# A change to a kernel

A Trainium2 kernel in raw Bass. Each change is traced through the code before it is run; then its result is given, and at the end why.

## The inputs

From the reference program:

~~~python
D_MODEL = 1024
BATCH = 1
SEQ = 256
DEPTH = 2
HEAD_DIM = 64
GROUP_W = D_MODEL // 4
MIX_W = 4 * GROUP_W
DIFF_HEADS = GROUP_W // HEAD_DIM
DIFF_QK_DIM = HEAD_DIM // 2
CONV_W = GROUP_W
CONV_KERNEL = 31
GMLP_HEADS = GROUP_W // HEAD_DIM
GMLP_W = GROUP_W
CHUNK = 128
FOX_HEADS = GROUP_W // HEAD_DIM
FOX_W = GROUP_W
D_FF = ((8 * D_MODEL // 3 + 127) // 128) * 128
Q_BLOCK = 128
N_MOD = 9
EPS = 1e-6
NEG_INF = -1e30
DIFF_Q0 = 0
DIFF_K0 = DIFF_Q0 + DIFF_HEADS * 2 * DIFF_QK_DIM
DIFF_V0 = DIFF_K0 + DIFF_HEADS * 2 * DIFF_QK_DIM
CONV0 = DIFF_V0 + DIFF_HEADS * HEAD_DIM
GMLP0 = CONV0 + 2 * CONV_W
FOX_Q0 = GMLP0 + 2 * GMLP_W
FOX_K0 = FOX_Q0 + FOX_W
FOX_V0 = FOX_K0 + FOX_W
FOX_F0 = FOX_V0 + FOX_W
IN_COLS = FOX_F0 + FOX_HEADS
DIL_GROUPS = ((128, 1), (512, 4), (2048, 16))
HEADS_PER_DIL_GROUP = 4
N_HEADS_A = HEADS_PER_DIL_GROUP * len(DIL_GROUPS)
N_HEADS_B = 6
N_HEADS_C = 6
N_HEADS = N_HEADS_A + N_HEADS_B + N_HEADS_C
MIX_WIDTH = N_HEADS * HEAD_DIM
def setup_inputs(seed=0):
    out = dict(first_inputs(seed))
    for name, value in second_inputs(seed + 1).items():
        if name != "x":
            out[name + "_2"] = value
    return out
def setup_inputs(seed=0):
    import zlib
    import numpy as np
    out = dict(_drawn_inputs(seed))
    spreads = {}
    factors = {'diff_qk_g': 7.763,
     'diff_out_g': 5.028,
     'conv_b': 7.022,
     'conv_norm_g': 5.49,
     'conv_norm_b': 8.0,
     'gmlp_norm_g': 8.0,
     'gmlp_norm_b': 8.0,
     'gmlp_bs': 3.074,
     'fox_qk_g': 8.0}
    for name, (base, spread) in spreads.items():
        noise = np.random.default_rng([zlib.crc32(name.encode()), seed]).standard_normal(out[name].shape)
        drawn = base * np.exp(spread * noise) if base else spread * noise
        out[name] = jnp.asarray(drawn.astype(out[name].dtype))
    for name, factor in factors.items():
        out[name] = (out[name] * factor).astype(out[name].dtype)
    return out
~~~

## The kernel

This version passes the check below. Parts that the changes do not touch are left out, as marked.

~~~python
from contextlib import ExitStack, contextmanager
import math
import numpy as np
import concourse.bass as bass
from concourse import mybir
F32 = mybir.dt.float32
F32R = mybir.dt.float32r
ALU = mybir.AluOpType
ACT = mybir.ActivationFunctionType
AX = mybir.AxisListType
P = 128
D = 1024
S = 256
L = 2
KT = D // P
# ... lines 16 to 28 left out
R_ADA_B, R_NORM_G, R_CONV_B, R_CONV_G, R_CONV_NB = 0, 72, 96, 98, 100
# ... lines 30 to 33 left out
O_BS = O_WST + 512
# ... lines 35 to 40 left out
    at, parts = {}, []
    def put(name, a):
        at[name] = sum(p.shape[1] for p in parts)
# ... lines 44 to 61 left out
        for half in (0, 8):
# ... lines 63 to 75 left out
    before = (k < q).astype(np.float32)
    before = np.concatenate([before[:P, :], before[P:, P:]], axis=1)
# ... lines 78 to 94 left out
        self.totals, self.bodies, self.marks = {}, {}, {}
# ... lines 96 to 99 left out
        self.e, self.own, self.plan, self.old = e, own, plan, old
        self.part, self.layer = "pre", None
# ... lines 102 to 111 left out
        self.layer = None
# ... lines 113 to 116 left out
    def step(self, mark=None, sem=None, by=1):
        s = sem or self.own
        k = s.name
        self.count[k] = self.count.get(k, 0) + by
        if mark:
            self.plan.marks[mark] = (s, self.part, self.count[k], self.loop)
        return by
    def _value(self, s, part, local, loop, back=0):
# ... lines 125 to 151 left out
    def freed(self, phase, i, before=False):
# ... lines 153 to 161 left out
    def at(self, mark=None, back=0):
        if mark is None:
            return self._value(self.own, self.part, self.count.get(self.own.name, 0), self.loop)
        if not self.old.marks:
            return 1
        s, part, local, loop = self.old.marks[mark]
        return self._value(s, part, local, loop, back)
# ... lines 169 to 178 left out
        self.plan.bodies[name] = max(n, self.plan.bodies.get(name, 0))
# ... lines 180 to 190 left out
FF_PARTS = ((0, 6), (6, 6), (12, 5), (17, 5))
DN_PARTS = ((0, 8), (8, 8), (16, 8), (24, 8))
# ... lines 193 to 202 left out
Z_UNITS = (("ca", (0, 1), 768, False), ("cg", (2, 3), 1024, False), ("dq", (4,), 0, False), ("dk", (5,), 256, False),
# ... lines 204 to 210 left out
def split_slot(phase, i):
    return (SPLIT_START[phase] + i) % 2
def k_tiles(phase, i):
    if phase in ("f1out", "f2out"):
        return FF_PARTS[i % 4]
    if phase == "dn":
        return DN_PARTS[i % 4]
    if phase[0] == "z" and i < 4:
        return 4 * (i % 2), 4
    return 0, 8
def halves(phase, i):
    n = k_tiles(phase, i)[1]
    return (0, (n + 1) // 2), ((n + 1) // 2, n // 2)
# ... lines 224 to 227 left out
        self.name, self.kind, self.maps, self.out_tile, self.half = name, kind, maps, out_tile, half
# ... lines 229 to 244 left out
    last = {}
# ... lines 246 to 250 left out
        before = last.get((kind, i))
        last[kind, i] = frees
# ... lines 253 to 274 left out
def build(nc, dram, out, at, old):
    plan = Plan()
    with ExitStack() as ctx:
        def sb(name, *shape, dtype=F32):
            return ctx.enter_context(nc.sbuf_tensor(name, [P, *shape], dtype))
        def sem(name):
            return ctx.enter_context(nc.semaphore(name))
        bank = ctx.enter_context(nc.psum_tensor("bank", [P, 8, 512], F32))
        ring = sb("ring", RING, 8, 256)
# ... lines 284 to 291 stand in the diff
        mod = sb("mod", MOD_TILES)
        der = sb("der", 64)
        cond = sb("cond", KT)
        norm2 = sb("norm2", 40)
        stat = sb("stat", 4, 16)
        small = sb("small", 64)
        arena = sb("arena", ARENA)
# ... lines 299 to 339 left out
        o2 = view(18432, KT, S)
        merged = view(9216, KT, S)
        up2 = rounded("up2", 0, 32, 2, S)
        tile2, turned2 = view(20480, SLOTS, SCW), view(20480 + SLOTS * SCW, SLOTS, SCW)
        raw, rot_tmp = view(20480, 2, 2 * S), view(20480 + 4 * S, 2, 2 * S)
        result, result_rows = view(0, KT, S), view(KT * S, 2, D)
# ... lines 346 to 351 stand in the diff
        weights_used = sem("weights_used")
        silu_done, relu_done = sem("silu_done"), sem("relu_done")
# ... lines 354 to 361 left out
        def done_by(mark):
            return {"turned": tensor_done, "arg": tensor_done, "out": tensor_done, "copied": scalar_done,
                    "max": vector_done, "sp": vector_done, "argm": vector_done}[mark.split()[0]]
# ... lines 365 to 371 left out
        def _(sp):
# ... lines 373 to 392 left out
            def ffn(s, w_in, w_out, layer, n0):
# ... lines 394 to 403 left out
                with eng.turns(s + "out", 2) as t:
                    for i in range(8):
# ... lines 406 to 411 left out
                        k0, nk = FF_PARTS[i % 4]
# ... lines 413 to 423 left out
            with eng.layers("two") as layer:
# ... lines 425 to 438 left out
                with eng.turns("dn", 2) as t:
                    for i in range(8):
                        k0, nk = DN_PARTS[i % 4]
                        fill("dn", i, nk,
                             chunk(dram["w_down_2"], layer, k0, nk, bass.ds(t * 512 + (i // 4) * 256, 256)))
            for t in range(2):
                sp.wait_ge(scalar_done, eng.at(f"result {t}"))
# ... lines 446 to 449 left out
        def _(pool):
# ... lines 451 to 456 left out
            def split(phase, i):
                r, q = slot_of(phase, i), split_slot(phase, i)
                for half, done in enumerate((weights_split, weights_free[r])):
                    k0, n = halves(phase, i)[half]
                    ks = slice(half * 4, half * 4 + n)
                    pool.wait_ge(weights_rounded, eng.split_chunk(phase, i) * 2 + half + 1)
# ... lines 463 to 490 left out
        def _(pe):
            eng = Engine(pe, tensor_done, plan, old)
            mm = pe.matmul
            for slot in weights_free:
                pe.sem_inc(slot, 1)
            pe.sem_inc(weights_used, eng.step(None, weights_used, 4))
            def turn(dst, src, mark=None):
                n = src.shape[0]
                i = pe.transpose(dst, src, ident[0:n, 0:n])
                if mark:
                    i.then_inc(tensor_done, eng.step(mark))
            def terms(out, w, w_lo, x, x_lo, token_major, start, stop):
                for i, (a, b) in enumerate(((w, x), (w, x_lo), (w_lo, x))):
                    if token_major:
                        a, b = b, a
                    last = mm(out, a, b, start=start and i == 0, stop=stop and i == 2)
                return last
            def half_ready(phase, i, half):
                if half == 0:
                    pe.wait_ge(weights_split, eng.split_chunk(phase, i) + 1)
                else:
                    pe.wait_ge(weights_free[slot_of(phase, i)], eng.freed(phase, i))
# ... lines 513 to 549 stand in the diff
                                             False, kx == 0, kx == total - 1)
                            if c == 1:
                                last.then_inc(weights_used, eng.step(f"used {phase} {i}" if half else
                                                                     f"half used {phase} {i}", weights_used))
                            elif half and i == chunks[-1]:
                                last.then_inc(tensor_done, eng.step(done))
            def plain_product(phase, chunks, x, outs, done, parts=((0, KT),), free=()):
                total = sum(n for _, n in parts)
                for i, (k0, nk) in zip(chunks, parts):
                    s = slot_of(phase, i)
                    for c in range(2):
                        if i == chunks[0]:
                            for by, mark, back in free[c:c + 1]:
                                pe.wait_ge(by, eng.at(mark, back))
                        if c == 0:
                            pe.wait_ge(weights_in[s], eng.arrived(phase, i))
                        for k in range(nk):
                            last = mm(outs[c], ring[:, s, k, c * P:(c + 1) * P], x[:, k0 + k, :],
                                      start=(k0 + k == 0), stop=(k0 + k == total - 1))
                        if c == 1:
                            last.then_inc(weights_free[s], 1)
# ... lines 571 to 578 stand in the diff
                for j in range(4):
                    last = mm(bank[:, 7, bass.ds(col + j, 1)], ada_acc[:, slot, j * P:(j + 1) * P], ones[:, 0:1],
                              start=True, stop=True)
                last.then_inc(ada_reduced, 1)
            pe.wait_ge(tables_in, 32)
            turn(bank[:, 4, 0:KT], rows_c[0:KT], "c turned")
            pe.wait_ge(x_in, 16)
            for k in range(KT):
# ... lines 587 to 601 left out
            def ffn(s, n0):
                with eng.turns(s + "in", PAIRS // 2) as t:
                    for j in range(2):
                        for r in range(2):
                            b = bank[:, 2 * j + r].rearrange("p (c s) -> p c s", c=2)
                            product(s + "in", (2 * j + r,), (b[:, 0], b[:, 1]),
                                    first=None if j or r else s,
                                    free=((vector_done, f"{s} mult {j}" if r else f"{s} gated {j}", 1),))
                        if s == "f1":
                            ada_reduce(n0 + t * 2 + j, j, t * 8 + 16 + 4 * j)
                for r in range(2):
                    b = bank[:, r].rearrange("p (c s) -> p c s", c=2)
                    product(s + "in", (2 * PAIRS - 2 + r,), (b[:, 0], b[:, 1]),
                            free=((vector_done, f"{s} mult 0" if r else f"{s} gated 0", 0),))
# ... lines 616 to 626 left out
            def scores(hd, q, k):
                for m, (qi, ki, _, _) in enumerate(hd.maps):
                    sbk, free = hd.sb[m]
                    if free:
                        pe.wait_ge(vector_done, eng.at(free))
# ... lines 632 to 643 left out
            def turned(hd, q, k, tile):
                if hd.kind == "stick":
                    (qi, ki, _, _), (pb, free) = hd.maps[0], hd.pb[0]
                    if free:
                        pe.wait_ge(done_by(free), eng.at(free))
# ... lines 649 to 658 left out
                for m in range(len(hd.pb)):
                    pb, free = hd.pb[m]
# ... lines 661 to 689 left out
            with eng.layers("one") as layer:
# ... lines 691 to 697 left out
                def z_unit(i):
                    name, chunks, _, tm = Z_UNITS[i]
                    b = bank[:, i % 4].rearrange("p (c s) -> p c s", c=2)
                    product("z", chunks, (b[:, 0], b[:, 1]), token_major=tm,
                            first="z" if i == 0 else None,
                            free=(z_free[name],) if name in z_free else ())
# ... lines 704 to 759 left out
                for i in range(4):
                    plain_product("o", (i,), mix, (bank[:, 2 * (i % 2), 0:S], bank[:, 2 * (i % 2) + 1, 0:S]), f"o {i}",
                                  free=((vector_done, f"h o {2 * i - 4}", 0), (vector_done, f"h o {2 * i - 3}", 0))
# ... lines 763 to 765 left out
            with eng.layers("two") as layer:
                norm_sum("z2")
                def z2_unit(i):
                    name, chunks, _, tm = Z2_UNITS[i]
                    b = bank[:, i % 4] if i < 18 else bank[:, i % 2]
                    b = b.rearrange("p (c s) -> p c s", c=2)
                    free = ()
                    if 4 <= i:
                        free = ((scalar_done, f"z2 out {i - 4 if i < 18 else i - 2}", 0),)
                    product("z2", chunks, (b[:, 0], b[:, 1]), token_major=tm, free=free,
                            first="z2" if i == 0 else None)
# ... lines 777 to 822 left out
                with eng.turns("up", 4) as t:
                    for i in range(4):
                        b = bank[:, i].rearrange("p (c s) -> p c s", c=2)
                        product("up", (i,), (b[:, 0], b[:, 1]), first=None if i else "up",
                                free=((vector_done, f"up split {i}", 1),))
# ... lines 828 to 835 left out
            for t in range(2):
                for k in range(KT):
                    pe.wait_ge(vector_done, eng.at(f"normed k final {k}"))
# ... lines 839 to 843 left out
        def _(act):
# ... lines 845 to 855 left out
            f(cond[:], bank[:, 4, 0:KT], ACT.Silu).then_inc(scalar_done, eng.step("cond"))
# ... lines 857 to 887 left out
            def round_chunk(phase, i):
                r, q = slot_of(phase, i), split_slot(phase, i)
                act.wait_ge(weights_in[r], eng.arrived(phase, i))
                for half, (k0, n) in enumerate(halves(phase, i)):
                    act.wait_ge(weights_used, eng.split_chunk(phase, i) * 2 + half + 1)
                    f(w_hi[:, q, half * 4:half * 4 + n], ring[:, r, k0:k0 + n], ACT.Copy).then_inc(weights_rounded, 1)
# ... lines 894 to 898 left out
                act.preload_act_table_set(name)
            ln_exp = "natural_log_exp_and_others"
# ... lines 901 to 909 stand in the diff
                    act.wait_ge(vector_done, eng.at(f"normed k {n} {k}"))
                    if shift is None:
                        i = f(hn[:, k, :], normed[:, k % 2], ACT.Copy)
                    else:
                        i = f(hn[:, k, :], normed[:, k % 2], ACT.Identity, bias=mod[:, shift + k:shift + k + 1])
                    i.then_inc(scalar_done, eng.step(f"hi {n} {k}"))
            def ffn(s):
                functions("silu_and_others")
                with eng.turns(s + "in", PAIRS // 2) as t:
                    for j in range(2):
                        act.wait_ge(weights_used, eng.at(f"used {s}in {2 * j}"))
# ... lines 921 to 927 left out
                act.wait_ge(weights_used, eng.at(f"used {s}in {2 * PAIRS - 2}"))
# ... lines 929 to 937 left out
            def squares(name, b, j, i):
                round_to("z", i + 1)
                act.wait_ge(weights_used, eng.at(f"used z {i}"))
                f(qs[:, j], bank[:, b], ACT.Square).then_inc(scalar_done, eng.step(f"{name} squares"))
            def group_rstd(name, b, j, width, after=None):
# ... lines 943 to 945 left out
                f(rr[:, j], bank[:, b], ACT.Ln, bias=eps, scale=1.0 / width).then_inc(scalar_done, eng.step())
                act.wait_ge(scalar_done, eng.at())
                f(rr[:, j], rr[:, j], ACT.Exp, scale=-0.5).then_inc(scalar_done, eng.step(f"{name} rstd"))
            def exps(hd, tile):
                st = stat[:, hd.u % 4]
                if hd.kind == "stick":
# ... lines 952 to 955 left out
                    f(t, bank[:, hd.sb[0][0], 0:SCW], ACT.Abs).then_inc(scalar_done, eng.step())
                    act.wait_ge(scalar_done, eng.at())
                    f(t, t, ACT.Exp, scale=-1.0).then_inc(scalar_done, eng.step())
                    act.wait_ge(scalar_done, eng.at())
                    f(t, t, ACT.Ln, bias=ones[:, 0:1]).then_inc(scalar_done, eng.step(f"ln {hd.name}"))
                    return
                act.wait_ge(vector_done, eng.at(f"neg {hd.name}"))
                scale = 32 ** -0.5 if hd.kind == "diff" else 1.0
# ... lines 964 to 994 left out
            with eng.layers("one"):
# ... lines 996 to 1048 left out
                def between(i):
# ... lines 1050 to 1062 left out
                    if i == 8:
# ... lines 1064 to 1066 left out
                        for j in range(2):
                            f(mix[:, 2 + j, :], cd[:, j, :], ACT.Silu,
                              bias=par[:, R_CONV_NB + j:R_CONV_NB + j + 1],
                              scale=par[:, R_CONV_G + j:R_CONV_G + j + 1]) \
# ... lines 1071 to 1076 left out
            with eng.layers("two"):
# ... lines 1078 to 1080 left out
                for i in range(18):
                    chunks = Z2_UNITS[i][1]
# ... lines 1083 to 1085 left out
                    if i in (5, 11):
                        if i == 5:
                            for a in range(2):
                                f(q2[:, 4 * i:4 * i + 4, :].rearrange("p (t a) s -> p t a s", a=2)[:, :, a],
                                  b.rearrange("p (t s) -> p t s", t=2), ACT.Identity,
                                  scale=tab("in64_eighth", 1, a)) \
# ... lines 1092 to 1095 left out
                    elif i < 12:
# ... lines 1097 to 1101 left out
                        f(raw[:, j], b, ACT.Copy).then_inc(scalar_done, eng.step(f"z2 out {i}"))
                    else:
                        c = 256 * (i - 12)
                        f(v2[:, :, c:c + 256], b.rearrange("p (t s) -> p t s", t=2), ACT.Copy) \
                            .then_inc(scalar_done, eng.step(f"z2 out {i}"))
                def gate_copy(i):
                    round_to("z2", min(Z2_UNITS[i][1][-1] + 1, TWO["z2"] - 1))
                    act.wait_ge(weights_used, eng.at(f"used z2 {Z2_UNITS[i][1][-1]}"))
                    c = 2 * (i - 18)
                    f(gates[:, c:c + 2, :], bank[:, i % 2].rearrange("p (t s) -> p t s", t=2), ACT.Copy) \
                        .then_inc(scalar_done, eng.step(f"z2 out {i}"))
# ... lines 1113 to 1128 left out
                def up_turn(t, last):
                    for i in range(4):
                        act.wait_ge(weights_used, eng.at(f"used up {i}"))
                        if i < 2:
                            act.wait_ge(vector_done, eng.at(f"up squared {i + 2}", 1))
                        else:
                            act.wait_ge(vector_done, eng.at(f"up squared {i - 2}"))
                        f(act_tmp[:, i % 2], bank[:, i], ACT.Relu) \
                            .then_inc(relu_done, eng.step(None if last else f"up relu {i}", relu_done))
# ... lines 1138 to 1143 left out
                        act.wait_ge(vector_done, eng.at(f"up squared {i}"))
                        f(up2[:, bass.ds(t * 8 + 2 * i, 2), 0, :] if not last else up2[:, 24 + 2 * i:26 + 2 * i, 0, :],
                          bank[:, i].rearrange("p (c s) -> p c s", c=2), ACT.Copy) \
                            .then_inc(relu_done, eng.step(None if last else f"up hi {i}", relu_done))
# ... lines 1148 to 1152 left out
            norm("final")
            for t in range(2):
                for j in range(2):
                    act.wait_ge(tensor_done, eng.at(f"result turned {t} {j}"))
                    f(result_rows[:, t, 512 * j:512 * (j + 1)],
                      bank[:, 2 * t + j], ACT.Copy).then_inc(scalar_done, eng.step(f"result {t}" if j else None))
# ... lines 1159 to 1161 left out
        def _(dve):
            eng = Engine(dve, vector_done, plan, old)
            tt, ts, stt = dve.tensor_tensor, dve.tensor_scalar, dve.scalar_tensor_tensor
            def col(t, i):
                return t[:, i:i + 1]
            def ada_sum(j, n, half, n0=None):
                if n0 is None:
                    dve.wait_ge(first_ada_in[j], half * 16 + 16)
                else:
                    dve.wait_ge(ada_in[j], half * 16 + 16)
                part = bank[:, 5 + j]
                ts(part, ada[:, j, 0], col(cond, 0), None, ALU.mult).then_inc(vector_done, eng.step())
                for k in range(1, KT - 1):
                    dve.wait_ge(vector_done, eng.at())
                    stt(part, ada[:, j, k], col(cond, k), part, ALU.mult, ALU.add) \
                        .then_inc(vector_done, eng.step())
                dve.wait_ge(vector_done, eng.at())
                if n0 is not None or n >= 2:
# ... lines 1180 to 1197 stand in the diff
            dve.wait_ge(tensor_done, eng.at("rows turned"))
            for l in range(L):
                dve.tensor_copy(par_all[:, l, 0:N_ROWS], bank[:, 5, l * P:l * P + N_ROWS])
# ... lines 1201 to 1204 left out
            for l in range(L):
                dve.wait_ge(tensor_done, eng.at(f"ws turned {l}"))
# ... lines 1207 to 1211 left out
            def scale_norm(n, gains, shift=None):
                dve.wait_ge(vector_done, eng.at())
                dve.wait_ge(scalar_done, eng.at(f"rstd {n}"))
                for k in range(KT + 1):
# ... lines 1216 to 1222 stand in the diff
                        dve.wait_ge(scalar_done, eng.at(f"hi {n} {k - 1}"))
                        if shift is None:
                            i = tt(hn_lo[:, k - 1, :], normed[:, (k - 1) % 2], hn[:, k - 1, :], ALU.subtract)
                        else:
# ... lines 1227 to 1233 stand in the diff
            def ffn(s, gate_at, n0, half0):
                with eng.turns(s + "in", PAIRS // 2) as t:
                    for j in range(2):
                        if s == "f1":
                            ada_sum(j, n0 + t * 2 + j, half0 + t, n0)
                        dve.wait_ge(silu_done, eng.at(f"{s} silu {j}"))
                        dve.wait_ge(weights_used, eng.at(f"used {s}in {2 * j + 1}"))
# ... lines 1241 to 1247 left out
                dve.wait_ge(weights_used, eng.at(f"used {s}in {2 * PAIRS - 1}"))
# ... lines 1249 to 1252 left out
                if s == "f1":
                    dve.wait_ge(ada_reduced, n0 + 10)
                    tt(mod[:, 16:56], bank[:, 7, 16:56], par[:, 16:56], ALU.add).then_inc(vector_done, eng.step())
# ... lines 1256 to 1260 left out
                with eng.turns(s + "out", 2) as t:
                    for j in range(2):
                        if s == "f1":
                            ada_sum(j, n0 + t * 2 + 10 + j, half0 + t + PAIRS // 2, n0)
# ... lines 1265 to 1270 stand in the diff
                                dve.wait_ge(weights_used, eng.at(f"used {s}out {4 * j + 3}"))
                            k = t * 4 + 2 * j + c
# ... lines 1273 to 1279 stand in the diff
                    t, sp_ = tile[:, hd.tp[0][0]], tile[:, hd.tp[1][0]]
                    if hd.tp[1][1]:
                        dve.wait_ge(tensor_done, eng.at(hd.tp[1][1]))
                    dve.wait_ge(scalar_done, eng.at(f"ln {hd.name}"))
                    stt(sp_, bank[:, hd.sb[0][0], 0:SCW], 0.0, t, ALU.max, ALU.add) \
# ... lines 1285 to 1288 left out
                for m, (_, _, _, mask) in enumerate(hd.maps):
                    dve.wait_ge(tensor_done, eng.at(f"scores {hd.name} {m}"))
                    dve.sem_inc(passed[1], 1)
                    for j, (c0, c1) in enumerate(((0, P), (P, SCW))):
                        dve.tensor_tensor_reduce(
                            out=tile[:, hd.tp[m][0], c0:c1], in0=bank[:, hd.sb[m][0], c0:c1],
                            in1=tab(mask, c1 - c0, c0), scale=1.0, scalar=-3e38, op0=ALU.add, op1=ALU.max,
# ... lines 1296 to 1306 left out
            def scaling(hd, tile):
# ... lines 1308 to 1315 left out
                if n == 3:
                    dve.tensor_reduce(st[:, 8:10], st[:, 10:16].rearrange("p (m j) -> p j m", j=2),
                                      AX.X, ALU.add).then_inc(vector_done, eng.step())
# ... lines 1319 to 1360 left out
            def attention(heads, tile, dst, filler):
                for i in range(len(heads) + STEPS_AFTER):
                    if i < len(heads):
                        maxima(heads[i], tile)
                    for j, hd in enumerate(heads):
# ... lines 1366 to 1371 left out
            with eng.layers("one") as layer:
# ... lines 1373 to 1375 left out
                dve.tensor_copy(small[:, 6:8], const[:, bass.ds(layer * 2 + at["lam_init"], 2)]) \
                    .then_inc(vector_done, eng.step("layer params"))
                dve.wait_ge(ada_reduced, n0)
                tt(mod[:, 0:16], bank[:, 7, 0:16], par[:, 0:16], ALU.add).then_inc(vector_done, eng.step())
                dve.wait_ge(vector_done, eng.at())
# ... lines 1381 to 1387 stand in the diff
                dve.wait_ge(vector_done, eng.at())
                gated_scale(8, 32, R_NORM_G + 8).then_inc(vector_done, eng.step())
# ... lines 1390 to 1397 left out
                dve.tensor_reduce(small[:, 8:9], small[:, 40:44], AX.X, ALU.add).then_inc(vector_done, eng.step())
# ... lines 1399 to 1402 left out
                dve.tensor_reduce(small[:, 0:2], ft[:, 2, 0:64].rearrange("p (a c) -> p a c", a=2), AX.X, ALU.add) \
# ... lines 1404 to 1410 left out
                def scale_q(name, b, j, dst, gain, maps):
                    dve.wait_ge(scalar_done, eng.at(f"{name} rstd"))
# ... lines 1413 to 1418 left out
                dve.wait_ge(weights_used, eng.at("used z 1"))
# ... lines 1420 to 1443 left out
                dve.tensor_tensor_scan(ft[:, 2, :], ones[:, 0:1].to_broadcast([P, S]), ft[:, 1, :], 0.0,
                                         ALU.mult, ALU.add).then_inc(vector_done, eng.step())
# ... lines 1446 to 1459 left out
                dve.wait_ge(scalar_done, eng.at("gate rstd"))
# ... lines 1461 to 1465 left out
                for k, op in ((0, ALU.mult), (1, ALU.add)):
                    i = tt(vg[:], vg[:], gain[:, k:k + 1].to_broadcast([P, 2, 256]), op)
                    i.then_inc(vector_done, eng.step("gate normed" if k else None))
                    if not k:
                        dve.wait_ge(vector_done, eng.at())
                for j in range(4):
# ... lines 1472 to 1475 left out
                    bias = par[r, O_BS + (j // 2) * P:O_BS + (j // 2 + 1) * P].rearrange("p (o t) -> p o t", o=1)
                    tt(dst, b, bias.to_broadcast([64, 2, P]), ALU.add).then_inc(vector_done, eng.step())
# ... lines 1478 to 1480 left out
                def between(i):
                    if i == 5:
                        dve.wait_ge(tensor_done, eng.at("conv mean"))
                        for j in range(2):
                            stt(cd[:, j, :], bank[:, 0, 0:S], -1.0 / 256, cv[:, j, :], ALU.mult, ALU.add) \
                                .then_inc(vector_done, eng.step("conv centred" if j else None))
                    if i == 7:
                        dve.wait_ge(scalar_done, eng.at("conv rstd"))
                        for j in range(2):
                            tt(cd[:, j, :], cd[:, j, :], rstd[:], ALU.mult) \
                                .then_inc(vector_done, eng.step("conv normed" if j else None))
                    if i == 9:
                        dve.wait_ge(scalar_done, eng.at("od rstd"))
                        for j in range(2):
                            stt(mix[:, j, :], od[:, j, :], col(der, 38), rr[:, 0, j * S:(j + 1) * S],
                                ALU.mult, ALU.mult).then_inc(vector_done, eng.step("od normed" if j else None))
                attention(HEADS_ONE, tile1,
                          lambda hd: od[:, hd.out_tile, :] if hd.kind == "diff" else mix[:, 6 + hd.out_tile, :],
                          between)
# ... lines 1500 to 1512 stand in the diff
                ffn("f2", 64, n0, half0)
            with eng.layers("two") as layer:
                dve.wait_ge(vector_done, eng.at())
# ... lines 1516 to 1521 stand in the diff
                sinb = tab("sin", S).rearrange("p (o s) -> p o s", o=1).to_broadcast([P, 2, S])
                for i in [x for x in range(12) if x not in (5, 11)]:
# ... lines 1524 to 1528 left out
                    half = i % 6 == 4
                    n = 1 if half else 2
# ... lines 1531 to 1533 left out
                    if i < 6:
                        tt(a[:, 0:n], a[:, 0:n], b[:, 0:n], ALU.add).then_inc(vector_done, eng.step())
                        if half:
# ... lines 1537 to 1542 left out
                    else:
                        k0 = 2 * (i - 6)
                        if half:
                            dve.tensor_copy(k2[:, k0 + 1, :], src[:, 1]).then_inc(vector_done, eng.step())
# ... lines 1547 to 1550 left out
                for i in range(4):
# ... lines 1552 to 1555 left out
                    for br in range(3):
# ... lines 1557 to 1562 left out
                        if br:
                            tt(dst, dst, t, ALU.add) \
                                .then_inc(vector_done, eng.step(f"merged {i}" if br == 2 else None))
                            dve.wait_ge(vector_done, eng.at())
# ... lines 1567 to 1579 stand in the diff
                    for i in range(4):
                        dve.wait_ge(relu_done, eng.at(f"up relu {i}"))
                        tt(bank[:, i], act_tmp[:, i % 2], bank[:, i], ALU.mult) \
                            .then_inc(vector_done, eng.step(f"up squared {i}"))
                        dve.wait_ge(relu_done, eng.at(f"up hi {i}"))
                        two = bass.ds(t * 8 + 2 * i, 2)
                        tt(up2[:, two, 1, :], bank[:, i].rearrange("p (c s) -> p c s", c=2), up2[:, two, 0, :],
                           ALU.subtract).then_inc(vector_done, eng.step(f"up split {i}"))
# ... lines 1588 to 1593 stand in the diff
                                dve.wait_ge(weights_used, eng.at(f"used dn {4 * j + 3}"))
# ... lines 1595 to 1602 stand in the diff
    return plan
def kernel(**inputs):
    import concourse.bacc as bacc
    from concourse.bass_utils import run_bass_kernel_spmd
    table, at = constant_tables()
    arrays = {name: np.ascontiguousarray(inputs[name]) for name in IN_NAMES}
    arrays["constants"] = table
    def program(old):
# ... lines 1611 to 1613 left out
        out = nc.dram_tensor("out_0", (1, S, D), F32, kind="ExternalOutput").ap()
# ... lines 1615 to 1619 left out
~~~

## The check

Each version is built for the chip and then run in the instruction-level simulator with its race detector on. The run must end, and the outputs must be finite and agree with the reference within bounds. A version can fail by a data race, a semaphore race, a deadlock, NaN or inf, wrong values, a read of memory that it has not written, or a refusal by the build. The simulator fills memory that was never written with NaN and refuses most reads of bytes that still belong to an earlier tile. The race detector takes semaphore waits and drains, with what follows from them, as order. Queue order serves between TensorE's matmuls and transposes, except in the row-tile case below; on another engine it does not order a compute instruction's write after an earlier compute instruction's read, whatever the distance. It also counts as data races, when nothing orders them, two engines on one PSUM bank and 32-partition quadrant, reads included; two matmuls from different row tiles of one tiling mode into one bank and quadrant; and two Pool instructions in which different Q7 cores both read or both write the same 16 partitions, the cores being counted from each operand's start partition. A wait on an engine's compute instruction covers its earlier compute instructions. Most reads of SBUF or PSUM bytes last written under another tensor's name are refused, padding included.

## Change 1, to the kernel above

~~~diff
--- before.py
+++ after.py
@@ -284,8 +284,7 @@
         w_hi, w_lo = sb("w_hi", 2, 8, 256, dtype=F32R), sb("w_lo", 2, 8, 256, dtype=F32R)
         h = sb("h", KT, S)
         hn, hn_lo = sb("hn", KT, S, dtype=F32R), sb("hn_lo", KT, S, dtype=F32R)
-        normed = sb("normed", 2, S)
-        square_sum = sb("square_sum", S)
+        square, square_sum = sb("square", S), sb("square_sum", S)
         rstd = sb("rstd", S)
         n_const = dram["constants"].shape[1]
         const = sb("const", n_const)
@@ -346,6 +345,8 @@
         def tab(name, n=P, off=0):
             return const[:, at[name] + off:at[name] + off + n]
         ident, ones = tab("ident"), tab("ones")
+        norm_total, norm_rstd = bank[:, 4, 0:S], bank[:, 4, S:2 * S]
+        normed = bank[:, 5].rearrange("p (a s) -> p a s", a=2)
         eps = tab("eps", 1)
         tensor_done, scalar_done = sem("tensor_done"), sem("scalar_done")
         vector_done, pool_done = sem("vector_done"), sem("pool_done")
@@ -513,37 +514,37 @@
             def product(phase, chunks, outs, token_major=False, free=(), first=None):
                 for by, mark, back in free:
                     pe.wait_ge(by, eng.at(mark, back))
-                for c in range(2):
-                    ws, xs = (slice(0, 256), slice(c * P, (c + 1) * P)) if token_major \
+                def cols(c):
+                    return (slice(0, 256), slice(c * P, (c + 1) * P)) if token_major \
                         else (slice(c * P, (c + 1) * P), slice(0, S))
-                    for i in chunks:
-                        q = split_slot(phase, i)
-                        for half, (k0, n) in enumerate(halves(phase, i)):
-                            if c == 0:
-                                half_ready(phase, i, half)
-                            for k in range(n):
-                                kx, kw = k_tiles(phase, i)[0] + k0 + k, half * 4 + k
-                                if first and c == 0:
-                                    pe.wait_ge(vector_done, eng.at(f"split {first} {kx}"))
-                                last = terms(outs[c], w_hi[:, q, kw, ws], w_lo[:, q, kw, ws], hn[:, kx, xs],
-                                             hn_lo[:, kx, xs], token_major, kx == 0, kx == KT - 1)
-                            if c == 1:
-                                last.then_inc(weights_used, eng.step(f"used {phase} {i}" if half else
-                                                                     f"half used {phase} {i}", weights_used))
+                for i in chunks:
+                    q = split_slot(phase, i)
+                    for half, (k0, n) in enumerate(halves(phase, i)):
+                        half_ready(phase, i, half)
+                        steps = [(c, k) for k in range(n) for c in range(2)] if first \
+                            else [(c, k) for c in range(2) for k in range(n)]
+                        for c, k in steps:
+                            ws, xs = cols(c)
+                            kx, kw = k_tiles(phase, i)[0] + k0 + k, half * 4 + k
+                            if first and c == 0:
+                                pe.wait_ge(vector_done, eng.at(f"split {first} {kx}"))
+                            last = terms(outs[c], w_hi[:, q, kw, ws], w_lo[:, q, kw, ws], hn[:, kx, xs],
+                                         hn_lo[:, kx, xs], token_major, kx == 0 and c == 0, kx == KT - 1 and c == 1)
+                        last.then_inc(weights_used, eng.step(f"used {phase} {i}" if half else
+                                                             f"half used {phase} {i}", weights_used))
             def out_product(phase, chunks, x, outs, done, free, last_x):
                 total = sum(k_tiles(phase, i)[1] for i in chunks)
                 for i in chunks:
                     q = split_slot(phase, i)
                     if i == chunks[-1]:
                         pe.wait_ge(vector_done, eng.at(last_x))
-                    for c in range(2):
-                        if i == chunks[0]:
-                            for by, mark, back in free[c:c + 1]:
-                                pe.wait_ge(by, eng.at(mark, back))
-                        ws = slice(c * P, (c + 1) * P)
-                        for half, (k0, n) in enumerate(halves(phase, i)):
-                            if c == 0:
-                                half_ready(phase, i, half)
+                    for half, (k0, n) in enumerate(halves(phase, i)):
+                        half_ready(phase, i, half)
+                        for c in range(2):
+                            if i == chunks[0] and half == 0:
+                                for by, mark, back in free[c:c + 1]:
+                                    pe.wait_ge(by, eng.at(mark, back))
+                            ws = slice(c * P, (c + 1) * P)
                             for k in range(n):
                                 kx, kw = k_tiles(phase, i)[0] + k0 + k, half * 4 + k
                                 last = terms(outs[c], w_hi[:, q, kw, ws], w_lo[:, q, kw, ws], x[:, kx, 0], x[:, kx, 1],
@@ -571,8 +572,10 @@
                         elif i == chunks[-1]:
                             last.then_inc(tensor_done, eng.step(done))
             def norm_sum(n):
+                pe.wait_ge(vector_done, eng.at("layer params" if n == "f1" else f"seven {n}"))
+                mm(norm_total, ones, square_sum[:], start=True, stop=False)
                 pe.wait_ge(vector_done, eng.at("layer params" if n == "f1" else f"h {n}"))
-                mm(bank[:, 4, 0:S], ones, square_sum[:], start=True, stop=True) \
+                mm(norm_total, ones, square[:], start=False, stop=True) \
                     .then_inc(tensor_done, eng.step(f"sum {n}"))
             def ada_reduce(n, slot, col):
                 pe.wait_ge(ada_summed, n + 1)
@@ -901,9 +904,9 @@
             def norm(n, shift=None):
                 functions(ln_exp)
                 act.wait_ge(tensor_done, eng.at(f"sum {n}"))
-                f(rstd[:], bank[:, 4, 0:S], ACT.Ln, bias=eps, scale=1.0 / D).then_inc(scalar_done, eng.step())
+                f(rstd[:], norm_total, ACT.Ln, bias=eps, scale=1.0 / D).then_inc(scalar_done, eng.step())
                 act.wait_ge(scalar_done, eng.at())
-                f(rstd[:], rstd[:], ACT.Exp, scale=-0.5).then_inc(scalar_done, eng.step(f"rstd {n}"))
+                f(norm_rstd, rstd[:], ACT.Exp, scale=-0.5).then_inc(scalar_done, eng.step(f"rstd {n}"))
                 if n == "final":
                     return
                 for k in range(KT):
@@ -1180,18 +1183,23 @@
                     dve.wait_ge(ada_reduced, n - 1)
                 stt(ada_acc[:, j], ada[:, j, KT - 1], col(cond, KT - 1), part, ALU.mult, ALU.add) \
                     .then_inc(ada_summed, 1)
-            def add_square(hk, mark):
-                dve.wait_ge(vector_done, eng.at())
-                tt(normed[:, 0], hk, hk, ALU.mult).then_inc(vector_done, eng.step())
-                dve.wait_ge(vector_done, eng.at())
-                tt(square_sum[:], square_sum[:], normed[:, 0], ALU.add).then_inc(vector_done, eng.step(mark))
+            def add_last_square(mark=None):
+                dve.wait_ge(vector_done, eng.at())
+                tt(square_sum[:], square_sum[:], square[:], ALU.add).then_inc(vector_done, eng.step(mark))
+            def take_square(hk, mark):
+                dve.wait_ge(vector_done, eng.at())
+                tt(square[:], hk, hk, ALU.mult).then_inc(vector_done, eng.step(mark))
+            def no_squares():
+                dve.memset(square[:], 0.0).then_inc(vector_done, eng.step())
+                dve.memset(square_sum[:], 0.0).then_inc(vector_done, eng.step())
             for k in range(4):
                 dve.wait_ge(tensor_done, eng.at(f"x turned {k}"))
                 dve.tensor_copy(h[:, 2 * k:2 * k + 2, :].rearrange("p k s -> p (k s)"), bank[:, k]) \
                     .then_inc(vector_done, eng.step("x" if k == 3 else None))
-            dve.memset(square_sum[:], 0.0).then_inc(vector_done, eng.step())
+            no_squares()
             for k in range(KT):
-                add_square(h[:, k, :], None)
+                add_last_square()
+                take_square(h[:, k, :], None)
             dve.wait_ge(scalar_done, eng.at("cond"))
             for n in range(ADA_PRE):
                 ada_sum(n % 2, n, n // 2)
@@ -1216,7 +1224,7 @@
                     if k < KT:
                         if k >= 2 and n != "final":
                             dve.wait_ge(vector_done, eng.at())
-                        stt(result[:, k] if n == "final" else normed[:, k % 2], h[:, k, :], gains(k), rstd[:],
+                        stt(result[:, k] if n == "final" else normed[:, k % 2], h[:, k, :], gains(k), norm_rstd,
                             ALU.mult, ALU.mult) \
                             .then_inc(vector_done, eng.step(f"normed k {n} {k}"))
                     if k and n != "final":
@@ -1227,7 +1235,7 @@
                             i = stt(hn_lo[:, k - 1, :], normed[:, (k - 1) % 2], col(mod, shift + k - 1),
                                     hn[:, k - 1, :], ALU.add, ALU.subtract)
                         i.then_inc(vector_done, eng.step(f"split {n} {k - 1}"))
-                dve.memset(square_sum[:], 0.0).then_inc(vector_done, eng.step())
+                no_squares()
             def gated_scale(dst, scale_at, gain_at):
                 return stt(der[:, dst:dst + 8], mod[:, scale_at:scale_at + 8], 1.0,
                            par[:, gain_at:gain_at + 8], ALU.add, ALU.mult)
@@ -1265,6 +1273,7 @@
                         else:
                             ada_sum(j, n0 + t * 2 + ADA_REST + j, half0 + t + ADA_REST // 2, n0)
                         for c in range(2):
+                            add_last_square(f"{s} added {j} {c}")
                             if c == 0:
                                 dve.wait_ge(tensor_done, eng.at(f"{s} out {j}"))
                             else:
@@ -1273,7 +1282,7 @@
                             hk = h[:, bass.ds(k, 1), :].rearrange("p o s -> p (o s)")
                             stt(hk, bank[:, out_bank(j, c), 0:S], der[:, bass.ds(k + 24, 1)], hk,
                                 ALU.mult, ALU.add).then_inc(vector_done, eng.step(f"{s} h {j} {c}"))
-                            add_square(hk, f"{s} squares {j} {c}")
+                            take_square(hk, f"{s} squares {j} {c}")
             def maxima(hd, tile):
                 st = stat[:, hd.u % 4]
                 if hd.kind == "stick":
@@ -1381,7 +1390,7 @@
                 gated_scale(0, 8, R_NORM_G).then_inc(vector_done, eng.step())
                 scale_norm("f1", lambda k: col(der, k), 0)
                 ffn("f1", 16, n0, half0)
-                plan.marks["h z"] = plan.marks["f1 squares 1 1"]
+                plan.marks["seven z"], plan.marks["h z"] = plan.marks["f1 added 1 1"], plan.marks["f1 squares 1 1"]
                 dve.wait_ge(ada_reduced, n0 + ADA_REST)
                 dve.wait_ge(vector_done, eng.at())
                 tt(mod[:, 56:72], bank[:, 7, 56:72], par[:, 56:72], ALU.add).then_inc(vector_done, eng.step())
@@ -1500,13 +1509,14 @@
                 for i in range(4):
                     for c in range(2):
                         k = 2 * i + c
+                        add_last_square("seven f2" if k == KT - 1 else None)
                         if c == 0:
                             dve.wait_ge(tensor_done, eng.at(f"o {i}"))
                         else:
                             dve.wait_ge(weights_free[slot_of("o", i)], eng.freed("o", i))
                         stt(h[:, k, :], bank[:, 2 * (i % 2) + c, 0:S], col(mod, 40 + k), h[:, k, :],
                             ALU.mult, ALU.add).then_inc(vector_done, eng.step(f"h o {k}"))
-                        add_square(h[:, k, :], "h f2" if k == KT - 1 else None)
+                        take_square(h[:, k, :], "h f2" if k == KT - 1 else None)
                 dve.wait_ge(vector_done, eng.at())
                 scale_norm("f2", lambda k: col(der, 16 + k), 48)
                 dve.tensor_copy(par, par_all[:, L - 1]).then_inc(vector_done, eng.step())
@@ -1516,6 +1526,7 @@
                 dve.tensor_copy(der[:, 0:8], norm2[:, bass.ds(layer * 8, 8)])
                 dve.tensor_copy(der[:, 8:16], norm2[:, bass.ds(layer * 8 + 16, 8)]) \
                     .then_inc(vector_done, eng.step("h z2"))
+                plan.marks["seven z2"] = plan.marks["h z2"]
                 dve.wait_ge(vector_done, eng.at())
                 scale_norm("z2", lambda k: col(der, k))
                 cosb = tab("cos", S).rearrange("p (o s) -> p o s", o=1).to_broadcast([P, 2, S])
@@ -1567,13 +1578,14 @@
                 for i in range(4):
                     for c in range(2):
                         k = 2 * i + c
+                        add_last_square("seven up" if k == KT - 1 else None)
                         if c == 0:
                             dve.wait_ge(tensor_done, eng.at(f"wo {i}"))
                         else:
                             dve.wait_ge(weights_free[slot_of("wo", i)], eng.freed("wo", i))
                         tt(h[:, k, :], bank[:, 2 * (i % 2) + c, 0:S], h[:, k, :], ALU.add) \
                             .then_inc(vector_done, eng.step(f"h wo {k}"))
-                        add_square(h[:, k, :], "h up" if k == KT - 1 else None)
+                        take_square(h[:, k, :], "h up" if k == KT - 1 else None)
                 dve.wait_ge(vector_done, eng.at())
                 scale_norm("up", lambda k: col(der, 8 + k))
                 with eng.turns("up", 4) as t:
@@ -1588,6 +1600,7 @@
                 with eng.turns("dn", 2) as t:
                     for j in range(2):
                         for c in range(2):
+                            add_last_square(f"dn added {j} {c}")
                             if c == 0:
                                 dve.wait_ge(tensor_done, eng.at(f"dn out {j}"))
                             else:
@@ -1595,8 +1608,8 @@
                             hk = h[:, bass.ds(t * 4 + 2 * j + c, 1), :].rearrange("p o s -> p (o s)")
                             tt(hk, bank[:, 2 * j + c, 0:S], hk, ALU.add) \
                                 .then_inc(vector_done, eng.step(f"dn h {j} {c}"))
-                            add_square(hk, f"dn squares {j} {c}")
-            plan.marks["h final"] = plan.marks["dn squares 1 1"]
+                            take_square(hk, f"dn squares {j} {c}")
+            plan.marks["seven final"], plan.marks["h final"] = plan.marks["dn added 1 1"], plan.marks["dn squares 1 1"]
             dve.wait_ge(vector_done, eng.at())
             scale_norm("final", lambda k: col(norm2, 32 + k))
             eng._close()
~~~

### Trace

1. Hunks in order.
- Tensors: `normed` (SBUF, [P,2,S]) goes; `square` (SBUF, [P,S]) comes. Net SBUF use falls.
- Views: `norm_total` is bank 4 columns 0:256, `norm_rstd` is bank 4 columns 256:512, `normed` is the whole of bank 5 in two halves.
- `product`: c moves inside chunk and half; start is set only for kx 0 with c 0, stop only for kx 7 with c 1.
- `out_product`: half becomes the outer loop, c the inner one.
- `norm_sum`: two accumulating matmuls, waiting on "seven n" and then "h n".
- ACT `norm`: Ln reads `norm_total` and Exp writes `norm_rstd` in PSUM.
- DVE: `add_square` becomes `add_last_square`, `take_square` and `no_squares`; `scale_norm` reads `norm_rstd` and writes PSUM `normed`.
- Callers: new marks "added", "seven f2", "seven up", and aliases "seven z", "seven z2", "seven final".

2. `product`, PSUM bits. Both outs lie in one bank: `b = bank[:, 2 * j + r].rearrange("p (c s) -> p c s", c=2)`. Does interleaving spoil the groups? With `first` set, the steps are (c0,k0), (c1,k0), (c0,k1) and so on. The very first matmul, kx 0, c 0, term 0, has start and clears the bank's bits. Terms 1 and 2 of c 0 add. The first term for c 1 has no start and finds its columns 256:512 clear, so it overwrites; later ones add. The Trainium skill's PSUM page names this as a working idiom: first_mm once per bank, disjoint columns. The order without `first` is c 0 for k 0..3, then c 1 for k 0..3, with the same result. For z chunks (0,1), `k_tiles` gives 0..3 and 4..7, so kx 0 occurs only in chunk 0. The missing stop on c 0 has no effect on the hardware by that page.

3. `product`, semaphores. Each half increments `weights_used` once, on its last matmul (c 1, k n-1), after every read of that half. The counts per chunk stay at two, "half used" then "used". ACT's `split_chunk * 2 + half + 1` against the initial 4 still fits: chunk 2 half 0 needs 5, which is chunk 0's first half. A reader of the bank waits for "used" of the last chunk, after both c. This closes.

4. `out_product`. Each c has its own start at kx 0. If both outs shared a bank, the c 1 start at half 0 would clear the bits of c 0. For dn the banks are `2 * j + c`, which differ. `out_bank` is left out, but before the change DVE read c 0's bank after `tensor_done` while PE wrote c 1, which the check would have counted as a conflict in one bank. So the banks differ. The `tensor_done` increment comes at half 1, c 0, when all of c 0 has been issued; `weights_used` comes at c 1 for each half. The free waits run once for each c at half 0 of the first chunk. Sound.

5. Squares. At the start `no_squares` zeroes both; each pass adds the old square, then takes a new one. After the last `take_square` the sum holds seven and `square` holds the eighth. In `norm_sum`, does the first matmul read a stable `square_sum`? "seven f2" is stepped on the add before the last h; nothing writes `square_sum` until `no_squares` after `rstd`, which follows "sum". For the loops, `plan.marks["f1 added 1 1"]` is the last add of a turn. For z2, both marks are "h z2". `ones` and `square` are both fp32 in SBUF, which is legal. The second matmul has start False and adds on set bits. Values agree.

6. Operand rules for PSUM. `stt(normed, h, gains, norm_rstd)` has one tensor from PSUM. The `hn_lo` ops read `normed` from PSUM and `hn` from SBUF, again one. Writes are fp32. All legal for DVE and ACT.

7. Bank 5 inside `scale_norm`: can two engines be on it at once? DVE's order for n "f1":
- k=0: `stt(normed[:, 0] ...)` writes bank 5 columns 0:256 and steps "normed k f1 0". `if k` is false, so there is no wait.
- k=1: `if k >= 2` is false, so no wait; `stt(normed[:, 1] ...)` writes bank 5 columns 256:512. Only then comes `dve.wait_ge(scalar_done, "hi f1 0")`.
ACT waits for "normed k f1 0" and then runs `f(hn[:, 0, :], normed[:, 0], ACT.Identity ...)`, which reads bank 5 columns 0:256. Nothing orders that read against DVE's k=1 write: ACT waits for value v of `vector_done`, the k=1 write brings v+1, and DVE has not waited for ACT.

8. Do disjoint columns help? The two accesses cover all 128 partitions, so all quadrants, of one bank. The PSUM page counts any pair of different engines on one bank and quadrant as a collision, disjoint columns included, and the check does the same. In SBUF the two halves of `normed` were a true double buffer; in one bank they are not.

9. Middle trip, k=4: DVE waits for its own count, writes half 0, then waits for "hi 4-1". ACT's read of half 1 (normed 3) was released by "normed k 3", and DVE's write of normed 4 again precedes the wait for hi 3. The own-queue wait covers split 2, which followed hi 2, not hi 3. So the pair is unordered here too. Last, k=8: there is no write, only a wait and a read, which is clean. The fault recurs for k=1..7 in each of f1, z, f2, z2 and up.

10. Bank 4: ACT reads and writes it between "sum" and "rstd", and DVE reads it after "rstd". Inside the norm nothing else visible touches it. Other users of bank 4 columns 256:512 and of bank 5 in attention are left out. `ada_sum` writes bank 5 on DVE itself and PE reads `ada_acc` in SBUF, so that adds no cross-engine access.

11. Weighing. Accumulation, counts and values hold up. The unordered ACT read and DVE write in bank 5 is present on every schedule at the first norm, before any output. No build refusal or deadlock is seen. The forecast is a data race by PSUM bank conflict.

Verdict before the run: it fails with a data race (chance of passing: 5 in 100).

### Result

The version failed with a data race.

~~~text
PsumBankConflict: PSUM bank conflict (core 0): Activation READ(bank) and the earlier DVE WRITE(bank) both use PSUM bank 5, partitions 0-31, and nothing orders them: the earlier instruction is DVE instruction #70 and engine Activation is only synchronized with DVE instructions through #69.
Prior Instruction I-11113 : DVE TensorScalarPtr out=[dt.float32@bank_set+2816:[[4096, 128], [1, 256]]] in=[dt.float32@h_set+256:[[2048, 128], [1, 256]], dt.float32@der_set+1:[[64, 128], [1, 1]], dt.float32@bank_set+2304:[[4096, 128], [1, 256]]] op0=AluOpType.mult reverse0=False op1=AluOpType.mult reverse1=False apply_transpose=False is_tensor_scalar_addr=False is_scalar_tensor_tensor=True is_tensor_tensor_scan=False negate_second_output=False  update:S[vector_done]++1
Current Instruction I-8257 : ACT Activation wait:S[vector_done]>=R[Activation_tmp_8254] out=[dt.float32r@hn_set:[[2048, 128], [1, 256]]] in=[dt.float32@bank_set+2560:[[4096, 128], [1, 256]], dt.float32@mod_set:[[72, 128], [1, 1]], 1, 0] func=ActivationFunctionType.Identity  update:S[scalar_done]++1
~~~

## Trying a fix

Steps 7 to 9 found this fault. DVE #70 (I-11113) writes `normed` 1 at bank offset 2816 while Activation I-8257, synchronized only through #69, reads `normed` 0 at 2560, both in bank 5. The halves need separate banks. Against step 10, `ada_sum(0)` also needs a wait behind the last splits' reads.

~~~diff
--- before.py
+++ after.py
@@ -347,5 +347,5 @@
         ident, ones = tab("ident"), tab("ones")
         norm_total, norm_rstd = bank[:, 4, 0:S], bank[:, 4, S:2 * S]
-        normed = bank[:, 5].rearrange("p (a s) -> p a s", a=2)
+        normed = bank[:, 5:7, 0:S]
         eps = tab("eps", 1)
         tensor_done, scalar_done = sem("tensor_done"), sem("scalar_done")
@@ -1236,4 +1236,5 @@
                                     hn[:, k - 1, :], ALU.add, ALU.subtract)
                         i.then_inc(vector_done, eng.step(f"split {n} {k - 1}"))
+                dve.wait_ge(vector_done, eng.at())
                 no_squares()
             def gated_scale(dst, scale_at, gain_at):
~~~

Even k uses bank 5 and odd k bank 6, so DVE writes one while ACT reads the other; the wait for hi k-1 precedes reuse of its bank. The added wait orders the split reads before the first `ada_sum` write and adds no count or space. The remaining risks are left-out users of bank 6 and `out_bank` possibly naming bank 4, where the earlier norm matmul would meet a DVE read. Both seem unlikely, since the norms follow the attention work. Chance of passing: 77 in 100.

The patched version passed the check.

The run confirms the patch in the simulator; the patched version was not run on a chip. The bank split cures the reported fault and leaves the double buffer working. No run tested the added wait alone, so its need is not proven. It runs in all six norms, though the `ada_sum` hazard concerns f1; before `ts(part, ...)` is another place. The forecast guessed at left-out bank users, and attention's order says nothing of `out_bank`. Its reason was also wrong: `scale_norm("f1", ...)`, for one, comes before `attention(HEADS_ONE, ...)` in each layer.

## Why change 1 failed

The deciding rule, stated by the check and by the Trainium skill's PSUM page, goes by bank and 32-partition quadrant, so disjoint columns do not help. Before the change both halves of `normed` lay in SBUF, where disjoint bytes suffice, and the wait for hi k-1 protected each half's reuse.

On a chip the reported overlap does harm: the PSUM page gives `PSUM_COLLISION`, status 1004 and mostly wrong data for the colliding reader.

The trace in hindsight. Steps 7 and 8 decided it, and their first trip k=1 is the one reported. Step 9's middle trip recounts correctly, and so does the `weights_used` arithmetic of step 3, 2·2+0+1=5.

Step 10 is incomplete: it closed `ada_sum` with "adds no cross-engine access" and left the same-engine write after read on bank 5 untested. The patched version adds a wait for it, which no run tested alone. Steps 4 and 10 leaned on left-out lines (`out_bank`, the attention banks). The patched version keeps the interleaved accumulation and the split squares, so the doubts about those are settled for the simulator.

To carry over. When a double buffer moves from SBUF to PSUM, check every pair of accesses by two engines, reads included. Each pair needs different banks, different quadrants or a wait that orders it. Also look at every other writer of those banks for a write to bytes that the same engine read earlier, with no wait between.
